# Reordering of the mixer's memory-key blocks, attention evacuations, convolution taps and output transposes across the tensor, scalar and vector engines

A Trainium2 kernel in raw Bass, reviewed for correctness before it was run.

## The reference

~~~python
import jax, jax.numpy as jnp
from jax import lax
import numpy as np
D_MODEL = 1024
BATCH = 1
SEQ = 256
DEPTH = 2
ATT_HEADS = 4
D_ATT = D_MODEL // 2
ATT_DV = D_ATT // ATT_HEADS
ATT_DK = ATT_DV // 2
CC_CH = D_MODEL // 4
CC_GROUPS = 4
CC_K = 31
SC_CH = D_MODEL // 4
SC_K = 3
D_MIX = D_ATT + CC_CH + SC_CH
Q_COLS = ATT_HEADS * 2 * ATT_DK
K_COLS = ATT_HEADS * 2 * ATT_DK
V_COLS = ATT_HEADS * ATT_DV
CC_COLS = 2 * CC_CH
SC_COLS = 3 * SC_CH
D_IN = Q_COLS + K_COLS + V_COLS + CC_COLS + SC_COLS
D_FF = ((8 * D_MODEL // 3 + 255) // 256) * 256
MEM_LEN = 256
XA_HEADS = 4
XA_HD = D_MODEL // XA_HEADS
Q_BLOCK = 128
EPS = 1e-6
kernel_name = "hymba_style_diffattn_conformer_shortconv_hybrid"
def rms_norm(x, g):
    xf = x.astype(jnp.float32)
    y = xf * lax.rsqrt(jnp.mean(xf * xf, axis=-1, keepdims=True) + EPS)
    return (y * g.astype(jnp.float32)).astype(x.dtype)
def layer_norm(x, g, b):
    xf = x.astype(jnp.float32)
    mu = jnp.mean(xf, axis=-1, keepdims=True)
    var = jnp.mean(jnp.square(xf - mu), axis=-1, keepdims=True)
    y = (xf - mu) * lax.rsqrt(var + EPS)
    return (y * g.astype(jnp.float32) + b.astype(jnp.float32)).astype(x.dtype)
def swiglu(h, w_gate, w_up, w_down):
    return (jax.nn.silu(h @ w_gate) * (h @ w_up)) @ w_down
def causal_depthwise_conv(u, w):
    k_w, c = w.shape
    return lax.conv_general_dilated(
        u, w[:, None, :].astype(u.dtype), window_strides=(1,), padding=[(k_w - 1, 0)],
        dimension_numbers=("NWC", "WIO", "NWC"), feature_group_count=c)
def diff_attention(q, k, v, lam, slopes):
    b, t = q.shape[0], q.shape[1]
    n_blocks = t // Q_BLOCK
    kpos = jnp.arange(t)
    scale = ATT_DK ** -0.5
    def block(i):
        start = i * Q_BLOCK
        qb = lax.dynamic_slice_in_dim(q, start, Q_BLOCK, axis=1)
        s = jnp.einsum("bqhcd,bkhcd->bhcqk", qb, k).astype(jnp.float32) * scale
        dist = (start + jnp.arange(Q_BLOCK))[:, None] - kpos[None, :]
        bias = -slopes[:, None, None] * dist.astype(jnp.float32)[None]
        s = jnp.where((dist >= 0)[None, None, None], s + bias[None, :, None], -jnp.inf)
        p = jax.nn.softmax(s, axis=-1)
        a = p[:, :, 0] - lam * p[:, :, 1]
        return jnp.einsum("bhqk,bkhd->bqhd", a.astype(v.dtype), v)
    out = lax.map(block, jnp.arange(n_blocks))
    return jnp.moveaxis(out, 0, 1).reshape(b, t, ATT_HEADS, ATT_DV)
def setup_inputs(seed: int = 0) -> dict:
    key = jax.random.key(seed)
    ks = iter(jax.random.split(key, 40))
    def nrm(shape, scale):
        return jax.random.normal(next(ks), shape, jnp.float32) * scale
    def gain(shape):
        return 1.0 + nrm(shape, 0.02)
    L, D, F = DEPTH, D_MODEL, D_FF
    return {
        "x": nrm((BATCH, SEQ, D), 1.0),
        "mem": nrm((BATCH, MEM_LEN, D), 1.0),
        "ffn1_norm": gain((L, D)),
        "ffn1_w_gate": nrm((L, D, F), D ** -0.5),
        "ffn1_w_up": nrm((L, D, F), D ** -0.5),
        "ffn1_w_down": nrm((L, F, D), F ** -0.5),
        "mix_norm": gain((L, D)),
        "w_in": nrm((L, D, D_IN), D ** -0.5),
        "lam_q1": nrm((L, ATT_DK), 0.1),
        "lam_k1": nrm((L, ATT_DK), 0.1),
        "lam_q2": nrm((L, ATT_DK), 0.1),
        "lam_k2": nrm((L, ATT_DK), 0.1),
        "diff_subln": gain((L, ATT_DV)),
        "cc_dw": nrm((L, CC_K, CC_CH), CC_K ** -0.5),
        "cc_dw_b": nrm((L, CC_CH), 0.01),
        "cc_ln_g": gain((L, CC_CH)),
        "cc_ln_b": nrm((L, CC_CH), 0.01),
        "sc_dw": nrm((L, SC_K, SC_CH), SC_K ** -0.5),
        "w_out": nrm((L, D_MIX, D), D_MIX ** -0.5),
        "xa_norm": gain((L, D)),
        "mem_norm": gain((L, D)),
        "xa_wq": nrm((L, D, XA_HEADS * XA_HD), D ** -0.5),
        "xa_wkv": nrm((L, D, 2 * XA_HEADS * XA_HD), D ** -0.5),
        "xa_wo": nrm((L, XA_HEADS * XA_HD, D), D ** -0.5),
        "ffn2_norm": gain((L, D)),
        "ffn2_w_gate": nrm((L, D, F), D ** -0.5),
        "ffn2_w_up": nrm((L, D, F), D ** -0.5),
        "ffn2_w_down": nrm((L, F, D), F ** -0.5),
        "final_norm": gain((D,)),
    }
def reference(x, mem, ffn1_norm, ffn1_w_gate, ffn1_w_up, ffn1_w_down, mix_norm, w_in,
              lam_q1, lam_k1, lam_q2, lam_k2, diff_subln, cc_dw, cc_dw_b, cc_ln_g, cc_ln_b,
              sc_dw, w_out, xa_norm, mem_norm, xa_wq, xa_wkv, xa_wo, ffn2_norm, ffn2_w_gate,
              ffn2_w_up, ffn2_w_down, final_norm):
    b, t, _ = x.shape
    slopes = 2.0 ** (-8.0 * jnp.arange(1, ATT_HEADS + 1, dtype=jnp.float32) / ATT_HEADS)
    for l in range(DEPTH):
        x = x + 0.5 * swiglu(rms_norm(x, ffn1_norm[l]), ffn1_w_gate[l], ffn1_w_up[l], ffn1_w_down[l])
        z = rms_norm(x, mix_norm[l]) @ w_in[l]
        zq, zk, zv, zc, zs = jnp.split(
            z, np.cumsum([Q_COLS, K_COLS, V_COLS, CC_COLS])[:].tolist(), axis=-1)
        lam_init = 0.8 - 0.6 * float(np.exp(-0.3 * l))
        lam = (jnp.exp(jnp.sum(lam_q1[l].astype(jnp.float32) * lam_k1[l].astype(jnp.float32)))
               - jnp.exp(jnp.sum(lam_q2[l].astype(jnp.float32) * lam_k2[l].astype(jnp.float32)))
               + lam_init)
        q = zq.reshape(b, t, ATT_HEADS, 2, ATT_DK)
        k = zk.reshape(b, t, ATT_HEADS, 2, ATT_DK)
        v = zv.reshape(b, t, ATT_HEADS, ATT_DV)
        o_att = diff_attention(q, k, v, lam, slopes)
        o_att = (rms_norm(o_att, diff_subln[l]) * (1.0 - lam_init)).reshape(b, t, D_ATT)
        ca, cg = jnp.split(zc, 2, axis=-1)
        u = ca * jax.nn.sigmoid(cg)
        u = causal_depthwise_conv(u, cc_dw[l]) + cc_dw_b[l]
        o_cc = jax.nn.silu(layer_norm(u, cc_ln_g[l], cc_ln_b[l]))
        gb, gc, hs = jnp.split(zs, 3, axis=-1)
        o_sc = gb * causal_depthwise_conv(gc * hs, sc_dw[l])
        x = x + jnp.concatenate([o_att, o_cc, o_sc], axis=-1) @ w_out[l]
        hq = (rms_norm(x, xa_norm[l]) @ xa_wq[l]).reshape(b, t, XA_HEADS, XA_HD)
        kv = rms_norm(mem, mem_norm[l]) @ xa_wkv[l]
        mk, mv = jnp.split(kv.reshape(b, MEM_LEN, 2, XA_HEADS, XA_HD), 2, axis=2)
        mk, mv = mk[:, :, 0], mv[:, :, 0]
        s = jnp.einsum("bqhd,bmhd->bhqm", hq, mk).astype(jnp.float32) * (XA_HD ** -0.5)
        p = jax.nn.softmax(s, axis=-1).astype(mv.dtype)
        o = jnp.einsum("bhqm,bmhd->bqhd", p, mv).reshape(b, t, XA_HEADS * XA_HD)
        x = x + o @ xa_wo[l]
        x = x + 0.5 * swiglu(rms_norm(x, ffn2_norm[l]), ffn2_w_gate[l], ffn2_w_up[l], ffn2_w_down[l])
    return rms_norm(x, final_norm)
_drawn_inputs = setup_inputs
def setup_inputs(seed=0):
    import zlib
    import numpy as np
    out = dict(_drawn_inputs(seed))
    spreads = {}
    factors = {'ffn1_norm': 3.739,
     'lam_q1': 3.103,
     'lam_k2': 2.801,
     'diff_subln': 4.854,
     'cc_dw_b': 7.347,
     'cc_ln_g': 6.607,
     'cc_ln_b': 8.0,
     'xa_norm': 8.0,
     'mem_norm': 8.0,
     'ffn2_norm': 6.05,
     'final_norm': 2.745}
    for name, (base, spread) in spreads.items():
        noise = np.random.default_rng([zlib.crc32(name.encode()), seed]).standard_normal(out[name].shape)
        drawn = base * np.exp(spread * noise) if base else spread * noise
        out[name] = __import__('jax').numpy.asarray(drawn.astype(out[name].dtype))
    for name, factor in factors.items():
        out[name] = (out[name] * factor).astype(out[name].dtype)
    return out
~~~

## The kernel before

This version passed the check below.

Parts that the change does not touch are left out, as marked.

~~~python
from contextlib import ExitStack
import concourse.bass as bass
from concourse import mybir
F32 = mybir.dt.float32
F32R = mybir.dt.float32r
BF16 = mybir.dt.bfloat16
ALU = mybir.AluOpType
ACT = mybir.ActivationFunctionType
AX_X = mybir.AxisListType.X
P = 128
EPS = 1e-6
NORMS = ("ffn1_norm", "mix_norm", "xa_norm", "ffn2_norm", "mem_norm")
D, T, L, F = 1024, 256, 2, 2816
HEADS, DK, DV = 4, 64, 128
CC, KC, KS = 256, 31, 3
XH, XD = 4, 256
KD = D // P
TT = T // P
N = 512
CF = P
STEPS = F // CF
LAST = STEPS - 1
BLOCK = 2048
RING = 3 * BLOCK
LOADS = 16
SLOTS_H = 4
OUT_ORDER = (3, 2, 0, 1)
AHEAD = 0
PIECES = ((0, 4),)
FFN_BLOCKS = 3 * STEPS
MIDDLE = 11 + 8 + 4 + 4 + 4
NB = 2 * FFN_BLOCKS + MIDDLE
NIN, NKV, NOUT, NQ, NO = 13, 8, 4, 6, 4
X_PARTS = ((0, 1), (1, 2), (2, 4), (4, 6), (6, 8))
# ... lines 35 to 63 left out
RING_BLOCKS = [((l,) + name, width) for l in range(L) for name, width in layer_blocks(l)]
INDEX = {name: i for i, (name, width) in enumerate(RING_BLOCKS)}
# ... lines 66 to 74 left out
PLACE, BEFORE = ring_places()
TRANSFERS = [2 if (name[1] == "q" and name[2] >= 4) or (name[1] == "in" and name[2] in (7, 8)) or (
# ... lines 77 to 79 left out
A_PAIR = (1, 0, 2, 3)
A_CC, A_SC, A_ATT = 0, 2, 4
C_GAIN = 0
C_SUB = C_GAIN + 8 * len(NORMS)
C_CCW = C_SUB + 1
C_CCB = C_CCW + 2 * KC
C_LNG = C_CCB + 2
C_LNB = C_LNG + 2
C_SCW = C_LNB + 2
C_LAM = C_SCW + 2 * KS
C_INIT = C_LAM + 4 * DK
C_REST = C_INIT + 1
NPAR = C_REST + 1
K_ID = 0
K_MEAN = K_ID + P
K_DIST = K_MEAN + P
NCONST = K_DIST + TT * T
MASKED = 1e30
# ... lines 98 to 107 left out
def hymba_kernel(nc, x_d, mem_d, memT_d, w_d, par_d, const_d, fin_d, out_d):
    ctx = ExitStack()
    with ctx:
        def sb(name, shape, dt=F32):
            return ctx.enter_context(nc.sbuf_tensor(name, shape, dt))
        def sem(name):
            return ctx.enter_context(nc.semaphore(name))
        def overlay(first, second):
            with nc.sbuf_tensor(*first) as early:
                pass
            return early, ctx.enter_context(nc.sbuf_tensor(*second))
# ... lines 119 to 204 left out
        GG = ctx.enter_context(nc.psum_tensor("G", [P, 4, N], F32))
        G = [GG[:, i, :] for i in range(4)]
        DD = ctx.enter_context(nc.psum_tensor("D", [P, 4, N], F32))
        DB = [DD[:, i, :] for i in range(4)]
# ... lines 209 to 239 left out
        s_bc = sem("rinv_in_psum")
        s_rbc = sem("rinv_broadcast")
        s_tail = sem("tail_copied")
        s_sum = sem("gate_up_summed")
        s_gu = sem("gate_up_scaled")
        s_silu = sem("silu_ready")
        s_h = sem("h_ready")
        s_hhi = sem("hT_hi_ready")
        s_hlo = sem("hT_lo_ready")
        s_piece = sem("last_piece_summed")
        s_end = sem("last_x_updated")
        s_sqr = sem("last_squares_ready")
        s_bias = sem("last_bias_ready")
        s_root = sem("last_root_ready")
        s_recip = sem("last_rinv_ready")
        s_gained = sem("x_times_final_gain")
        s_fin = [sem(f"final_ready{i}") for i in range(4)]
        s_mhi = sem("mem_hi_ready")
        s_mlo = sem("mem_lo_ready")
        conv_pe = signals("conv_pe", ["uT", "sT", "gbT", "mean", "var"])
        conv_act = signals("conv_act", ["sig", "uT", "gbc", "sT", "gbT", "sc0", "acchi", "schi", "sqhi", "std",
                                        "cchi"])
        conv_dve = signals("conv_dve", ["u", "gch", "sc", "acc", "acclo", "sq", "sclo", "sqlo", "norm", "cclo"])
        att_pe = signals("att_pe", "kT0 kT1 S0 S1 S2 aT0 pv0 aT1 pv1 aT2 pv2 oT0 oT1".split())
        att_act = signals("att_act", ("q0 q1 k kT v elam exp0 kv0 kv1 aT0 exp1 kv2 o0 sso0 kv3 aT1 exp2 on0 kv4 aT2 o1 kv5 "
                                      "oT0 oT1").split())
        att_dve = signals("att_dve", ("lam2 qlo0 qlo1 klo max0 max1 lam a0 kvlo0 kvlo1 max2 a1 kvlo2 a2 kvlo3 kvlo4 sso1 kvlo5 on1 "
                                      "oT0 oT1").split())
        att_pool = signals("att_pool", ["bias", "ro0", "ro1"])
        xa_pe = signals("xa_pe", "q0 S0 S1 pT0 pT1 pv0 S2 pv1 S3 pT2 pT3 pv2 pv3".split())
        xa_act = signals("xa_act", "hq0 hq1 exp0 exp1 hq2 pT0 hq3 pT1 oT0 oT1 exp2 exp3 pT2 pT3 oT2 oT3".split())
        xa_dve = signals("xa_dve", "hq0 hq1 max0 p0 max1 p1 pT0 hq2 hq3 pT1 oT0 max2 oT1 p2 max3 p3 pT2 pT3 oT2 oT3".split())
        SCALE = DK ** -0.5
        XSCALE = XD ** -0.5
        GROUPS = ((0, 0, 4), (1, 0, 2), (1, 2, 2))
        SLOPES = [2.0 ** (-8.0 * (h + 1) / HEADS) for h in range(HEADS)]
        def part(i):
            return slice(PLACE[i], PLACE[i] + RING_BLOCKS[i][1])
        def heads(l, stage):
            return [i for i, ((bl, bs, n), _) in enumerate(RING_BLOCKS)
                    if (bl, bs) == (l, stage) and (n in (0, 1, 2, 3) if stage in ("in", "q") else n[0] == "gu" and n[1] < 2)]
        def after_ffn(l, f):
            return heads(l, "in") if f == 0 else heads(l + 1, "ffn1") if l + 1 < L else []
        def last_of(l, stage):
            n = {"ffn1": ("last",), "ffn2": ("last",), "out": NOUT - 1, "o": NO - 1}[stage]
            return INDEX[l, stage, n]
        LAST_STAGES = ("ffn1", "out", "o", "ffn2")
        FACTORS = (0.5, 1.0, 1.0, 0.5)
        ENDS = ((0, 0, N), (0, N, D), (1, 0, N), (1, N, D))
# ... lines 289 to 307 left out
        STORED = ((0, 0, N), (0, N, D), (1, 0, 3 * P), (1, 3 * P, D))
# ... lines 309 to 319 left out
        K_BANKS = (DD[:, 2:4, :], GG[:, 0:2, :])
        def pair(bank):
            return bank[:, :].rearrange("p (k t) -> p k t", k=2)
        HQ = (GG[:, 0:2, :], GG[:, 2:4, :], DD[:, 0:2, :], DD[:, 2:4, :])
        XA_S = G
        XA_PT = (G[2], G[3], G[0], G[1])
        XA_O = G
        S_BANKS = (DD[:, 0:2, :], GG[:, 0:2, :], GG[:, 2:4, :])
        Q_BANKS = (GG[:, 2:4, :], GG[:, 0:2, :])
        AT, PV = DB[0], DB[1]
        MEAN, VAR = G[2], G[3]
# ... lines 331 to 456 left out
        def _(act):
            A = nc.scalar.activation
# ... lines 459 to 535 left out
            def memory_hi(l, k):
                act.wait_ge(s_mraw, 16 * l + 16)
                act.wait_ge(s_par, 16 * l + 16)
                A(m_hi[:, k, :], m_raw[:, k, :], ACT.Copy, scale=gain("mem_norm", k)).then_inc(s_mhi, 1)
            def memory_squares(t):
                act.drain()
# ... lines 542 to 580 left out
            def mixer(l):
                def q_hi(ch):
                    act.wait_ge(s_blk, INDEX[l, "in", 0] + 8 + ch)
                    A(qk_hi[:, 2 * ch:2 * ch + 2, :], Q_BANKS[ch][:, :, 0:T], ACT.Copy
                      ).then_inc(att_act.sem, att_act.one(f"q{ch}"))
                norm_start(4 * l + 1)
                split(l, "in", 4)
# ... lines 588 to 590 left out
                for t in range(TT):
                    last = A(sig[:, t, :], G[t][:, CC:2 * CC], ACT.Sigmoid, scale=rinv[:, t:t + 1])
                last.then_inc(conv_act.sem, conv_act.one("sig"))
                split(l, "in", 6)
                act.wait_ge(conv_pe.sem, conv_pe.at(l, "uT"))
                A(u_pad[:, :, KC - 1:], DB[0][:, :].rearrange("p (c t) -> p c t", c=2), ACT.Copy
                  ).then_inc(conv_act.sem, conv_act.one("uT"))
                if l == 0:
                    act.wait_ge(s_mbc, 1)
                    A(rmem_bc[:, :], DB[3][:, 0:T], ACT.Copy, scale=float(CC)).then_inc(s_mrbc, 1)
                split(l, "in", 7)
                act.wait_ge(s_blk, INDEX[l, "in", 0] + 6)
                for t in range(TT):
                    last = A(gbc[:, t, :], G[2 + t][:, :], ACT.Copy, scale=rinv[:, t:t + 1])
                last.then_inc(conv_act.sem, conv_act.one("gbc"))
                split(l, "in", 8)
                split(l, "in", 9)
                q_hi(0)
                act.wait_ge(conv_pe.sem, conv_pe.at(l, "sT"))
                A(s_pad[:, :, KS - 1:], DB[1][:, :].rearrange("p (c t) -> p c t", c=2), ACT.Copy
                  ).then_inc(conv_act.sem, conv_act.one("sT"))
                act.wait_ge(conv_pe.sem, conv_pe.at(l, "gbT"))
                A(gbT[:, :, :], DB[2][:, :].rearrange("p (c t) -> p c t", c=2), ACT.Copy
                  ).then_inc(conv_act.sem, conv_act.one("gbT"))
                act.drain()
                for c in range(2):
                    last = A(accs[:, c, :], s_pad[:, c, 0:T], ACT.Copy, scale=col(C_SCW + c * KS))
                last.then_inc(conv_act.sem, conv_act.one("sc0"))
                split(l, "in", 10)
                q_hi(1)
# ... lines 621 to 623 left out
                for t in range(TT):
                    last = A(zqk[:, 1, t, :], G[2 + t][:, :], ACT.Copy, scale=rinv[:, t:t + 1])
                last.then_inc(att_act.sem, att_act.one("k"))
                split(l, "kv", 0)
                split(l, "kv", 1)
                for b in range(2):
                    act.wait_ge(att_pe.sem, att_pe.at(l, f"kT{b}"))
                    last = A(qk_hi[:, HEADS + 2 * b:HEADS + 2 * b + 2, :], pair(DB[1 + b]), ACT.Copy)
                last.then_inc(att_act.sem, att_act.one("kT"))
                act.wait_ge(s_blk, INDEX[l, "in", 0] + 13)
                for t in range(TT):
                    last = A(v_sb[:, t, :], G[t][:, :], ACT.Copy, scale=rinv[:, t:t + 1])
                last.then_inc(att_act.sem, att_act.one("v"))
                act.wait_ge(att_dve.sem, att_dve.at(l, "lam2"))
                A(elam[:, :], lam2[:, :], ACT.Exp).then_inc(att_act.sem, att_act.one("elam"))
                act.wait_ge(s_rmem, 1)
                def exp(g):
                    t, _, n = GROUPS[g]
                    W = P * (t + 1)
# ... lines 643 to 645 left out
                    for c in range(2):
                        for i in range(n):
                            w = slice(i * W, (i + 1) * W)
                            at = slice(c * n + i, c * n + i + 1)
                            last = A(e_pair[:, c, w], s_groups[g][:, c, w], ACT.Exp, scale=qscale[:, t:t + 1], bias=nmx[:, g, at],
                                     accum_out=den[:, at])
                    last.then_inc(att_act.sem, att_act.one(f"exp{g}"))
                def aT_copy(g):
                    act.wait_ge(att_pe.sem, att_pe.at(l, f"aT{g}"))
                    A(probT[:, :, :], AT[:, :].rearrange("p (k t) -> p k t", k=4), ACT.Copy
                      ).then_inc(att_act.sem, att_act.one(f"aT{g}"))
                def o_copy(t):
                    act.wait_ge(att_pe.sem, att_pe.at(l, ("pv0", "pv2")[t]))
                    for h in range(HEADS):
                        last = A(o_sb[:, h, :], PV[:, h * DV:(h + 1) * DV], ACT.Copy, scale=rsum[:, t, h:h + 1])
                    last.then_inc(att_act.sem, att_act.one(f"o{t}"))
                def k_hi(i):
                    act.wait_ge(s_blk, INDEX[l, "kv", 0] + i + 1)
                    A(kx_hi[:, 2 * i:2 * i + 2, :], K_BANKS[i % 2][:, :, 0:T], ACT.Copy
                      ).then_inc(att_act.sem, att_act.one(f"kv{i}"))
                def v_hi(ch):
                    act.wait_ge(s_blk, INDEX[l, "kv", 0] + 2 * ch + 2)
                    for b in range(2):
                        last = A(vx_hi[:, b, (ch - 2) * N:(ch - 1) * N], kv_banks(ch)[b][:, :], ACT.Copy,
                                 scale=rmem[:, b:b + 1])
                    last.then_inc(att_act.sem, att_act.one(f"kv{ch + 2}"))
                split(l, "kv", 2)
                exp(0)
                k_hi(0)
                split(l, "kv", 3)
                k_hi(1)
                aT_copy(0)
                exp(1)
                split(l, "kv", 4)
                k_hi(2)
                o_copy(0)
                act.drain()
                for h in range(HEADS):
                    last = A(on_sb[:, 0, h, :], o_sb[:, h, :], ACT.Square, accum_out=sso[:, 0, h:h + 1])
                last.then_inc(att_act.sem, att_act.one("sso0"))
                split(l, "kv", 5)
                k_hi(3)
                aT_copy(1)
                exp(2)
                act.wait_ge(conv_dve.sem, conv_dve.at(l, "acc"))
                A(a_hi[:, A_ATT:A_ATT + 2, :], acc[:, :, :], ACT.Copy).then_inc(conv_act.sem, conv_act.one("acchi"))
                split(l, "kv", 6)
                act.wait_ge(att_pool.sem, att_pool.at(l, "ro0"))
                for h in range(HEADS):
                    last = A(on_sb[:, 0, h, :], o_sb[:, h, :], ACT.Copy, scale=ro[:, 0, h:h + 1])
                last.then_inc(att_act.sem, att_act.one("on0"))
                split(l, "kv", 7)
                act.wait_ge(conv_dve.sem, conv_dve.at(l, "sc"))
                A(a_hi[:, A_SC:A_SC + 2, :], accs[:, :, :], ACT.Copy).then_inc(conv_act.sem, conv_act.one("schi"))
                act.wait_ge(conv_dve.sem, conv_dve.at(l, "sq"))
                A(a_hi[:, A_ATT + 2:, :], sq[:, :, :], ACT.Copy).then_inc(conv_act.sem, conv_act.one("sqhi"))
                v_hi(2)
                aT_copy(2)
                split(l, "out", 0)
                act.wait_ge(conv_pe.sem, conv_pe.at(l, "var"))
                A(std[:, :], VAR[:, 0:T], ACT.Sqrt, bias=eps[:, 0:1]).then_inc(conv_act.sem, conv_act.one("std"))
                split(l, "out", 1)
                o_copy(1)
                act.wait_ge(conv_dve.sem, conv_dve.at(l, "norm"))
                for c in range(2):
                    A(sq[:, c, :], acc[:, c, :], ACT.Silu, scale=col(C_LNG + c), bias=col(C_LNB + c))
                act.drain()
                A(a_hi[:, A_CC:A_CC + 2, :], sq[:, :, :], ACT.Copy).then_inc(conv_act.sem, conv_act.one("cchi"))
                v_hi(3)
                def o_hi(t):
                    act.wait_ge(att_pe.sem, att_pe.at(l, f"oT{t}"))
                    A(a_hi[:, A_ATT:, tok(t)], G[2 + t][:, :].rearrange("p (h t) -> p h t", h=HEADS), ACT.Copy,
                      scale=gsub[:, 0:1]).then_inc(att_act.sem, att_act.one(f"oT{t}"))
                split(l, "out", 2)
                o_hi(0)
# ... lines 721 to 726 left out
            def cross(l):
# ... lines 728 to 730 left out
                def hq_hi_part(h):
                    if h == 0:
                        act.wait_ge(xa_pe.sem, xa_pe.at(l, "q0"))
                    else:
                        act.wait_ge(s_blk, INDEX[l, "q", 0] + 3 + h)
                    A(hq_hi[:, 2 * h:2 * h + 2, :], HQ[h][:, :, 0:T], ACT.Copy).then_inc(xa_act.sem, xa_act.one(f"hq{h}"))
                def exp(h):
                    act.wait_ge(xa_dve.sem, xa_dve.at(l, f"max{h}"))
                    for t in range(TT):
                        last = A(e_sb[:, h % 2, t, :], s_sb[:, t, 0:T], ACT.Exp, bias=nmx[:, 0, 2 * (h % 2) + t:2 * (h % 2) + t + 1],
                                 accum_out=den[:, 2 * (h % 2) + t:2 * (h % 2) + t + 1])
                    last.then_inc(xa_act.sem, xa_act.one(f"exp{h}"))
                def pT_hi(h):
                    act.wait_ge(xa_pe.sem, xa_pe.at(l, f"pT{h}"))
                    A(p_hi[:, 2 * (h % 2):2 * (h % 2) + 2, :], pair(XA_PT[h]), ACT.Copy
                      ).then_inc(xa_act.sem, xa_act.one(f"pT{h}"))
                def oT_hi(h):
                    act.wait_ge(xa_pe.sem, xa_pe.at(l, f"pv{h}"))
                    A(a_hi[:, 2 * h:2 * h + 2, :], pair(XA_O[h]), ACT.Copy).then_inc(xa_act.sem, xa_act.one(f"oT{h}"))
                hq_hi_part(0)
                hq_hi_part(1)
# ... lines 752 to 785 left out
            def scaled(i):
                t, lo, hi = STORED[i]
                act.wait_ge(s_recip, t + 1)
                act.wait_ge(s_gained, t + 1)
                A(y[:, t, lo:hi], y[:, t, lo:hi], ACT.Copy, scale=rinv[:, t:t + 1]).then_inc(s_fin[i], 1)
            for p, (t, lo, hi) in enumerate(ENDS):
                act.drain()
# ... lines 793 to 806 left out
        def _(dve):
            V = nc.vector
# ... lines 809 to 814 left out
            def a_lo_part(q, ks):
                for k in ks:
                    dve.wait_ge(s_ahi, 8 * q + k + 1)
                    V.scalar_tensor_tensor(a_lo[:, k, :], xT(k, q), gain(NORMS[q % 4], k),
                                           a_hi[:, k, :].bitcast(F32), ALU.mult, ALU.subtract).then_inc(s_alo, 1)
            def x_update(n, factor):
                for t in range(TT):
# ... lines 822 to 948 left out
            def mixer(l):
# ... lines 950 to 964 left out
                dve.wait_ge(s_rinv, l * 4 + 2)
                dve.wait_ge(conv_act.sem, conv_act.at(l, "sig"))
                for t in range(TT):
                    last = V.scalar_tensor_tensor(u_sb[:, t, :], G[t][:, 0:CC], rinv[:, t:t + 1], sig[:, t, :],
                                                  ALU.mult, ALU.mult)
                last.then_inc(conv_dve.sem, conv_dve.one("u"))
                split(l, "in", 6)
                def taps(ks):
                    for n, j in enumerate(ks):
                        to = (acc, acc2)[j % 2]
# ... lines 975 to 985 left out
                def short_conv():
                    dve.wait_ge(conv_act.sem, conv_act.at(l, "sc0"))
                    for j in range(1, KS):
                        for c in range(2):
# ... lines 990 to 992 left out
                    V.tensor_tensor(accs[:, :, :], accs[:, :, :], gbT[:, :, :], ALU.mult
                                    ).then_inc(conv_dve.sem, conv_dve.one("sc"))
                dve.wait_ge(conv_act.sem, conv_act.at(l, "uT"))
                taps(range(0, 3))
                split(l, "in", 7)
                taps(range(3, 8))
                split(l, "in", 8)
                dve.wait_ge(conv_act.sem, conv_act.at(l, "gbc"))
                dve.wait_ge(s_blk, INDEX[l, "in", 0] + 7)
                for t in range(TT):
                    last = V.scalar_tensor_tensor(gch[:, t, :], G[t][:, 0:CC], rinv[:, t:t + 1],
                                                  gbc[:, t, CC:2 * CC], ALU.mult, ALU.mult)
                last.then_inc(conv_dve.sem, conv_dve.one("gch"))
                taps(range(8, 9))
                split(l, "in", 9)
                taps(range(9, 13))
                def q_lo(ch):
                    dve.wait_ge(att_act.sem, att_act.at(l, f"q{ch}"))
                    h = slice(2 * ch, 2 * ch + 2)
                    V.tensor_tensor(qk_lo[:, h, :], Q_BANKS[ch][:, :, 0:T], qk_hi[:, h, :].bitcast(F32), ALU.subtract)
                    dve.drain()
                    V.tensor_tensor(qk_lo[:, h, :], Q_BANKS[ch][:, :, T:], qk_lo[:, h, :].bitcast(F32), ALU.add
                                    ).then_inc(att_dve.sem, att_dve.one(f"qlo{ch}"))
                def k_lo():
                    dve.wait_ge(att_act.sem, att_act.at(l, "kT"))
                    for b in range(2):
                        h = slice(HEADS + 2 * b, HEADS + 2 * b + 2)
                        last = V.tensor_tensor(qk_lo[:, h, :], pair(DB[1 + b]), qk_hi[:, h, :].bitcast(F32), ALU.subtract)
                    last.then_inc(att_dve.sem, att_dve.one("klo"))
                q_lo(0)
                short_conv()
                for n in range(3):
                    split(l, "in", 10 + n)
                    if n == 0:
                        q_lo(1)
                    taps(range((13, 17, 21)[n], (17, 21, 24)[n]))
                split(l, "kv", 0)
                taps(range(24, 26))
                k_lo()
                split(l, "kv", 1)
                def kx_lo_part(i):
                    dve.wait_ge(att_act.sem, att_act.at(l, f"kv{i}"))
                    k = slice(2 * i, 2 * i + 2)
                    V.tensor_tensor(kx_lo[:, k, :], K_BANKS[i % 2][:, :, 0:T], kx_hi[:, k, :].bitcast(F32), ALU.subtract)
                    dve.drain()
                    V.tensor_tensor(kx_lo[:, k, :], K_BANKS[i % 2][:, :, T:], kx_lo[:, k, :].bitcast(F32), ALU.add
                                    ).then_inc(att_dve.sem, att_dve.one(f"kvlo{i}"))
                def vx_lo_part(ch):
                    dve.wait_ge(att_act.sem, att_act.at(l, f"kv{ch + 2}"))
                    for b in range(2):
                        w = slice((ch - 2) * N, (ch - 1) * N)
                        last = V.scalar_tensor_tensor(vx_lo[:, b, w], kv_banks(ch)[b][:, :], rmem[:, b:b + 1],
                                                      vx_hi[:, b, w].bitcast(F32), ALU.mult, ALU.subtract)
                    last.then_inc(att_dve.sem, att_dve.one(f"kvlo{ch + 2}"))
                def scores(g):
                    t, h0, n = GROUPS[g]
                    W = P * (t + 1)
                    dve.wait_ge(att_pe.sem, att_pe.at(l, f"S{g}"))
                    if g == 0:
                        dve.wait_ge(att_pool.sem, att_pool.at(l, "bias"))
                    if (l, g) == (0, 0):
                        dve.wait_ge(s_const, 16)
                    dist = const[:, K_DIST + t * T:K_DIST + t * T + W].rearrange("p (c w) -> p c w", c=1
                                                                                 ).to_broadcast([P, 2, W])
                    for i in range(n):
# ... lines 1058 to 1065 left out
                def combine(g):
                    t, h0, n = GROUPS[g]
                    W = P * (t + 1)
                    dve.wait_ge(att_act.sem, att_act.at(l, f"exp{g}"))
                    V.reciprocal(rden[:, 0:n], den[:, n:2 * n])
                    V.reciprocal(rsum[:, t, h0:h0 + n], den[:, 0:n])
# ... lines 1072 to 1079 left out
                def o_squares(t):
                    dve.wait_ge(att_act.sem, att_act.at(l, f"o{t}"))
                    for h in range(HEADS):
                        last = V.scalar_tensor_tensor(on_sb[:, t, h, :], o_sb[:, h, :], 1.0, o_sb[:, h, :],
# ... lines 1084 to 1091 left out
                scores(1)
                dve.wait_ge(att_act.sem, att_act.at(l, "elam"))
                V.scalar_tensor_tensor(lam[:, :], elam[:, 0:1], col(C_INIT), elam[:, 1:2], ALU.add, ALU.subtract
                                       ).then_inc(att_dve.sem, att_dve.one("lam"))
# ... lines 1096 to 1107 left out
                V.tensor_tensor(acc[:, :, :], acc[:, :, :], acc2[:, :, :], ALU.add
                                ).then_inc(conv_dve.sem, conv_dve.one("acc"))
                combine(2)
                dve.wait_ge(conv_act.sem, conv_act.at(l, "acchi"))
                V.tensor_tensor(a_lo[:, A_ATT:A_ATT + 2, :], acc[:, :, :], a_hi[:, A_ATT:A_ATT + 2, :].bitcast(F32),
                                ALU.subtract).then_inc(conv_dve.sem, conv_dve.one("acclo"))
                kx_lo_part(3)
                split(l, "kv", 6)
# ... lines 1116 to 1119 left out
                V.tensor_tensor(sq[:, :, :], acc[:, :, :], acc[:, :, :], ALU.mult
                                ).then_inc(conv_dve.sem, conv_dve.one("sq"))
                dve.wait_ge(conv_act.sem, conv_act.at(l, "schi"))
                V.tensor_tensor(a_lo[:, A_SC:A_SC + 2, :], accs[:, :, :], a_hi[:, A_SC:A_SC + 2, :].bitcast(F32),
                                ALU.subtract).then_inc(conv_dve.sem, conv_dve.one("sclo"))
                dve.wait_ge(conv_act.sem, conv_act.at(l, "sqhi"))
                V.tensor_tensor(a_lo[:, A_ATT + 2:, :], sq[:, :, :], a_hi[:, A_ATT + 2:, :].bitcast(F32),
                                ALU.subtract).then_inc(conv_dve.sem, conv_dve.one("sqlo"))
                split(l, "kv", 7)
                vx_lo_part(2)
                split(l, "out", 0)
                dve.wait_ge(conv_act.sem, conv_act.at(l, "std"))
                V.reciprocal(std[:, :], std[:, :])
                dve.drain()
                for c in range(2):
                    last = V.tensor_tensor(acc[:, c, :], acc[:, c, :], std[:, :], ALU.mult)
                last.then_inc(conv_dve.sem, conv_dve.one("norm"))
                split(l, "out", 1)
                o_squares(1)
                vx_lo_part(3)
                dve.wait_ge(conv_act.sem, conv_act.at(l, "cchi"))
                V.tensor_tensor(a_lo[:, A_CC:A_CC + 2, :], sq[:, :, :],
                                a_hi[:, A_CC:A_CC + 2, :].bitcast(F32), ALU.subtract
                                ).then_inc(conv_dve.sem, conv_dve.one("cclo"))
                o_norm(1)
                def o_lo(t):
                    dve.wait_ge(att_act.sem, att_act.at(l, f"oT{t}"))
                    V.scalar_tensor_tensor(a_lo[:, A_ATT:, tok(t)], G[2 + t][:, :].rearrange("p (h t) -> p h t", h=HEADS),
                                           gsub[:, 0:1], a_hi[:, A_ATT:, tok(t)].bitcast(F32), ALU.mult, ALU.subtract
# ... lines 1149 to 1272 left out
        def _(pe):
            M = nc.tensor.matmul
            TR = nc.tensor.transpose
# ... lines 1276 to 1419 left out
            def ffn(l, f):
# ... lines 1421 to 1442 left out
                def rinv_broadcast():
                    pe.wait_ge(s_diag, 2 * l + f + 1)
                    M(DB[0][:, 0:T], mean_r[:, :], diag_hi, start=True, stop=False)
                    M(DB[0][:, 0:T], mean_r[:, :], diag_lo, start=False, stop=True).then_inc(s_bc, 1)
                if q:
                    rinv_broadcast()
# ... lines 1449 to 1476 left out
            def mixer(l):
                first_blocks(l, 4 * l + 1)
                wide(l, "in", 4, a_hi, a_lo, G[2:4], range(4))
                pe.wait_ge(conv_dve.sem, conv_dve.at(l, "u"))
                transpose_pairs(lambda t, i: u_sb[:, t, i * P:(i + 1) * P], [DB[0]], conv_pe, ["uT"])
                if l == 0:
# ... lines 1483 to 1487 left out
                wide(l, "in", 6, a_hi, a_lo, G[0:2], range(8), cols=CC)
                pe.wait_ge(conv_act.sem, conv_act.at(l, "gbc"))
                def self_queries(ch):
                    whi, wlo = weights(INDEX[l, "in", 7 + ch])
                    head_columns(a, whi, wlo, (0, 1), (G[2:4], G[0:2])[ch], range(KD), T).then_inc(s_blk, 1)
                self_queries(0)
                pe.wait_ge(conv_dve.sem, conv_dve.at(l, "gch"))
                transpose_pairs(lambda t, i: gch[:, t, i * P:(i + 1) * P], [DB[1]], conv_pe, ["sT"])
                transpose_pairs(lambda t, i: gbc[:, t, i * P:(i + 1) * P], [DB[2]], conv_pe, ["gbT"])
# ... lines 1497 to 1501 left out
                wide(l, "in", 11, a_hi, a_lo, G[0:2], range(4))
                pe.wait_ge(conv_act.sem, conv_act.at(l, "gbT"))
                pe.wait_ge(att_act.sem, att_act.at(l, "k"))
                transpose_pairs(lambda t, i: zqk[:, 1, t, i * P:(i + 1) * P], [DB[1], DB[2]], att_pe, ["kT0", "kT1"])
                wide(l, "in", 12, a_hi, a_lo, G[0:2], range(4, 8))
                PRODUCTS = ((qk_hi, qk_hi), (qk_hi, qk_lo), (qk_lo, qk_hi))
                def S(g):
                    t, h0, n = GROUPS[g]
                    W = P * (t + 1)
                    if g == 1:
                        pe.wait_ge(att_act.sem, att_act.at(l, "v"))
                    for i in range(n):
                        for m, (q, k) in enumerate(PRODUCTS):
# ... lines 1515 to 1525 left out
                def pv(g):
                    t, h0, n = GROUPS[g]
                    pe.wait_ge(att_act.sem, att_act.at(l, f"aT{g}"))
                    if g == 1:
                        pe.wait_ge(att_act.sem, att_act.at(l, "o0"))
                    for i in range(n):
                        d = slice((h0 + i) * DV, (h0 + i + 1) * DV)
# ... lines 1533 to 1540 left out
                def moment(event, k, bank):
                    pe.wait_ge(conv_dve.sem, conv_dve.at(l, {"mean": "acclo", "var": "sqlo"}[event]))
                    for c in range(2):
                        M(bank[:, 0:T], mean_r[:, :], a_hi[:, k + c, :], start=c == 0, stop=False)
                        last = M(bank[:, 0:T], mean_r[:, :], a_lo[:, k + c, :], start=False, stop=c == 1)
                    last.then_inc(conv_pe.sem, conv_pe.one(event))
                BETWEEN = {5: lambda: moment("mean", A_ATT, MEAN), 6: lambda: moment("var", A_ATT + 2, VAR)}
                def kv(i):
                    if i == 1:
                        pe.wait_ge(att_dve.sem, att_dve.at(l, "max1"))
                    if i in (2, 3, 4, 6):
                        pe.wait_ge(att_dve.sem, att_dve.at(l, f"kvlo{(0, 0, 0, 1, 2, 0, 3)[i]}"))
                    if (l, i) == (0, 0):
                        pe.wait_ge(s_mrbc, 1)
                    if i < 4:
                        whi, wlo = weights(INDEX[l, "kv", i])
                        head_columns(m, whi, wlo, (0, 1), (DB[2:4], G[0:2])[i % 2], range(KD), T).then_inc(s_blk, 1)
                        return
                    wide(l, "kv", i, m_hi, m_lo, kv_banks(i // 2), range(4 * (i % 2), 4 * (i % 2) + 4),
                         between=BETWEEN.get(i))
                kv(0)
                kv(1)
                aT(0)
                kv(2)
                pv(0)
                kv(3)
                aT(1)
                kv(4)
                pv(1)
                kv(5)
                aT(2)
                kv(6)
                pv(2)
                kv(7)
                def out(i, between=None):
                    k = 2 * A_PAIR[i]
                    down(l, "out", i, a_hi, a_lo, (k, k + 1), False, between=between)
                def columns_free():
                    pe.wait_ge(att_dve.sem, att_dve.at(l, "kvlo4"))
                def o_transposes(t):
                    norms = (att_act, att_dve)[t]
                    pe.wait_ge(norms.sem, norms.at(l, f"on{t}"))
                    for h in range(HEADS):
                        last = TR(G[2 + t][:, h * P:(h + 1) * P], on_sb[:, t, h, :], ident)
                    last.then_inc(att_pe.sem, att_pe.one(f"oT{t}"))
                pe.wait_ge(conv_dve.sem, conv_dve.at(l, "sclo"))
                k = 2 * A_PAIR[0]
                pe.wait_ge(att_act.sem, att_act.at(l, "o1"))
                first_down(l, "out", 0, a_hi, a_lo, (k, k + 1), columns_free)
                o_transposes(0)
                pe.wait_ge(conv_dve.sem, conv_dve.at(l, "cclo"))
                out(1, between=lambda: o_transposes(1))
                pe.wait_ge(att_dve.sem, att_dve.at(l, "oT1"))
                out(2)
                k = 2 * A_PAIR[3]
                last_down(4 * l + 1, a_hi, a_lo, (k, k + 1))
            def cross(l):
                pe.wait_ge(att_dve.sem, att_dve.at(l, "kvlo5"))
                first_queries(l, 4 * l + 2)
                def S(h):
                    pe.wait_ge(xa_dve.sem, xa_dve.at(l, f"hq{h}"))
                    for t in range(TT):
                        out = XA_S[h][:, t * T:(t + 1) * T]
                        for k in range(2 * h, 2 * h + 2):
                            M(out, hq_hi[:, k, tok(t)], kx_hi[:, k, :], start=(t, k) == (0, 2 * h), stop=False)
                            M(out, hq_hi[:, k, tok(t)], kx_lo[:, k, :], start=False, stop=False)
                            last = M(out, hq_lo[:, k, tok(t)], kx_hi[:, k, :], start=False, stop=(t, k) == (1, 2 * h + 1))
                    last.then_inc(xa_pe.sem, xa_pe.one(f"S{h}"))
                def pT(h):
                    pe.wait_ge(xa_dve.sem, xa_dve.at(l, f"p{h}"))
                    if h >= 2:
                        pe.wait_ge(xa_dve.sem, xa_dve.at(l, f"oT{h - 2}"))
                    for t in range(TT):
                        for k in range(2):
                            last = TR(XA_PT[h][:, k * T + t * P:k * T + (t + 1) * P],
                                      e_sb[:, h % 2, t, k * P:(k + 1) * P], ident)
                    last.then_inc(xa_pe.sem, xa_pe.one(f"pT{h}"))
                def pv(h):
# ... lines 1619 to 1627 left out
                    last.then_inc(xa_pe.sem, xa_pe.one(f"pv{h}"))
                def o(h, between=None):
                    pe.wait_ge(xa_dve.sem, xa_dve.at(l, f"oT{h}"))
                    down(l, "o", h, a_hi, a_lo, (2 * h, 2 * h + 1), h == 0, between=between)
# ... lines 1632 to 1655 left out
def kernel(**inputs):
# ... lines 1657 to 1736 left out
    args = [nc.dram_tensor(k, v.shape, F32, kind="ExternalInput").ap() for k, v in arrays.items()]
    out = nc.dram_tensor("out_dram", (T, D), F32, kind="ExternalOutput").ap()
# ... lines 1739 to 1742 left out
~~~

## The change

The change re-interleaves the mixer so that the tensor engine issues memory key/value blocks back to back (`kv(2)`, `kv(3)`, then `kv(4)`, `kv(5)`) while other engines prepare the attention probabilities. The scalar engine evacuates `k_hi(3)` before `o_copy(0)` and defers the head-norm squares until after `exp(2)` and the convolution's high part. The vector engine moves one convolution tap behind `k_lo` and a weight split. Both output transposes now run before the second `out` block instead of one running inside it.

~~~diff
--- before.py
+++ after.py
@@ -260,9 +260,9 @@
         conv_act = signals("conv_act", ["sig", "uT", "gbc", "sT", "gbT", "sc0", "acchi", "schi", "sqhi", "std",
                                         "cchi"])
         conv_dve = signals("conv_dve", ["u", "gch", "sc", "acc", "acclo", "sq", "sclo", "sqlo", "norm", "cclo"])
         att_pe = signals("att_pe", "kT0 kT1 S0 S1 S2 aT0 pv0 aT1 pv1 aT2 pv2 oT0 oT1".split())
-        att_act = signals("att_act", ("q0 q1 k kT v elam exp0 kv0 kv1 aT0 exp1 kv2 o0 sso0 kv3 aT1 exp2 on0 kv4 aT2 o1 kv5 "
+        att_act = signals("att_act", ("q0 q1 k kT v elam exp0 kv0 kv1 aT0 exp1 kv2 kv3 o0 aT1 exp2 sso0 on0 kv4 aT2 o1 kv5 "
                                       "oT0 oT1").split())
         att_dve = signals("att_dve", ("lam2 qlo0 qlo1 klo max0 max1 lam a0 kvlo0 kvlo1 max2 a1 kvlo2 a2 kvlo3 kvlo4 sso1 kvlo5 on1 "
                                       "oT0 oT1").split())
         att_pool = signals("att_pool", ["bias", "ro0", "ro1"])
@@ -677,19 +677,19 @@
                 aT_copy(0)
                 exp(1)
                 split(l, "kv", 4)
                 k_hi(2)
+                split(l, "kv", 5)
+                k_hi(3)
                 o_copy(0)
+                aT_copy(1)
+                exp(2)
+                act.wait_ge(conv_dve.sem, conv_dve.at(l, "acc"))
+                A(a_hi[:, A_ATT:A_ATT + 2, :], acc[:, :, :], ACT.Copy).then_inc(conv_act.sem, conv_act.one("acchi"))
                 act.drain()
                 for h in range(HEADS):
                     last = A(on_sb[:, 0, h, :], o_sb[:, h, :], ACT.Square, accum_out=sso[:, 0, h:h + 1])
                 last.then_inc(att_act.sem, att_act.one("sso0"))
-                split(l, "kv", 5)
-                k_hi(3)
-                aT_copy(1)
-                exp(2)
-                act.wait_ge(conv_dve.sem, conv_dve.at(l, "acc"))
-                A(a_hi[:, A_ATT:A_ATT + 2, :], acc[:, :, :], ACT.Copy).then_inc(conv_act.sem, conv_act.one("acchi"))
                 split(l, "kv", 6)
                 act.wait_ge(att_pool.sem, att_pool.at(l, "ro0"))
                 for h in range(HEADS):
                     last = A(on_sb[:, 0, h, :], o_sb[:, h, :], ACT.Copy, scale=ro[:, 0, h:h + 1])
@@ -1026,11 +1026,12 @@
                     if n == 0:
                         q_lo(1)
                     taps(range((13, 17, 21)[n], (17, 21, 24)[n]))
                 split(l, "kv", 0)
-                taps(range(24, 26))
+                taps(range(24, 25))
                 k_lo()
                 split(l, "kv", 1)
+                taps(range(25, 26))
                 def kx_lo_part(i):
                     dve.wait_ge(att_act.sem, att_act.at(l, f"kv{i}"))
                     k = slice(2 * i, 2 * i + 2)
                     V.tensor_tensor(kx_lo[:, k, :], K_BANKS[i % 2][:, :, 0:T], kx_hi[:, k, :].bitcast(F32), ALU.subtract)
@@ -1561,21 +1562,21 @@
                 kv(0)
                 kv(1)
                 aT(0)
                 kv(2)
+                kv(3)
                 pv(0)
-                kv(3)
                 aT(1)
                 kv(4)
+                kv(5)
                 pv(1)
-                kv(5)
                 aT(2)
                 kv(6)
                 pv(2)
                 kv(7)
-                def out(i, between=None):
+                def out(i):
                     k = 2 * A_PAIR[i]
-                    down(l, "out", i, a_hi, a_lo, (k, k + 1), False, between=between)
+                    down(l, "out", i, a_hi, a_lo, (k, k + 1), False)
                 def columns_free():
                     pe.wait_ge(att_dve.sem, att_dve.at(l, "kvlo4"))
                 def o_transposes(t):
                     norms = (att_act, att_dve)[t]
@@ -1587,10 +1588,11 @@
                 k = 2 * A_PAIR[0]
                 pe.wait_ge(att_act.sem, att_act.at(l, "o1"))
                 first_down(l, "out", 0, a_hi, a_lo, (k, k + 1), columns_free)
                 o_transposes(0)
+                o_transposes(1)
                 pe.wait_ge(conv_dve.sem, conv_dve.at(l, "cclo"))
-                out(1, between=lambda: o_transposes(1))
+                out(1)
                 pe.wait_ge(att_dve.sem, att_dve.at(l, "oT1"))
                 out(2)
                 k = 2 * A_PAIR[3]
                 last_down(4 * l + 1, a_hi, a_lo, (k, k + 1))
~~~

## The check

The check is the build for the chip, then a run in the instruction-level simulator with its race detector on. The run must end, and the outputs must be finite and agree with the reference within bounds. The ways it can end:

A. it passes
B. a data race: two accesses to the same memory (SBUF, PSUM or DRAM) that nothing orders, a PSUM bank conflict among them
C. a semaphore race: a wait that different increments can meet, or an increment or clear that is not ordered with a wait and can change what the wait sees
D. deadlock or hang: instructions wait on each other for ever, whether the build finds the cycle, the simulator stops, or the run times out
E. NaN or inf turns up in an output or on the way
F. wrong values: finite, but they differ from the reference by more than the check allows
G. a read of memory that was never written or still holds another tile's data, or an access out of bounds
H. the build refuses the kernel: no space, an operand or instruction that the hardware rules do not allow, or a check of the builder such as low-precision accumulation
I. the chip stops the program with an error

## The review, before the run

**Event numbering, scalar engine.** `att_act` is a count, so its name list must match issue order. The new code issues exp0, kv0, kv1, aT0, exp1, kv2, kv3, o0, aT1, exp2, sso0, on0, kv4, aT2, o1, kv5. The edited list reads the same. `acchi` belongs to `conv_act` and still falls between `sc0` and `schi`. The order of `att_pe` is still aT0 pv0 aT1 pv1 aT2 pv2 oT0 oT1. `att_dve` is untouched, since taps signal nothing there. `s_blk` counts weight blocks, and the kv blocks keep their order among themselves.

**Implied orderings lost.** kv3 no longer implies o0 or sso0, and aT1 and exp2 no longer imply sso0.
- `o_sb` is still read by `on0`, later than sso0 in both versions, so nobody could have reused it on the strength of those waits.
- `on_sb[:, 0]` is rewritten only after `ro0`, which needs sso0.
- `act.drain()` still stands between `o_copy(0)` and the squares.

**Deadlock, first half.**
- `kv(3)` needs kvlo1, hence kv1, which the scalar engine signals before it waits on anything from pv0.
- `k_hi(3)` waits for `kv(3)`, now ahead of pv0, and `o_copy(0)` then waits for pv0. This has no cycle.
- The scalar split of kv 5 follows `k_hi(2)`, so kv 2 has finished. A three-block ring then has its slot free.

**Deadlock, `kv(5)`.** Its `between` waits for acclo, and it now precedes `pv(1)` and `aT(2)`.
- acclo needs a2, acc and acchi.
- On the scalar side that means o0, aT1 and exp2. On the tensor side it means pv0 and aT1, both before `kv(4)`.
- Nothing visible on that chain needs pv1 or aT2.
- sso0 then lets Pool produce `ro0`, and `on0` follows before the `schi`/`sqhi` that `kv(6)` needs through sqlo.

**PSUM banks.**
- `kv(3)` writes G[0:2] behind kvlo1.
- `kv(4)` waits for kvlo2 and `kv(6)` for kvlo3, the last readers of the two `K_BANKS`.
- `pv(0)` precedes `aT(1)` and waits for the aT0 copy, so DB[0] is free.
- `pv(1)` waits for o0 before rewriting DB[1].
- MEAN in G[2] is written after acclo, which follows max2, so S2 has been read.

**`probT`.** `aT_copy(1)` waits for aT1, which the tensor engine issues after pv0, so the old contents have been consumed.

**Output transposes.**
- `o_transposes(1)` writes G[3], which is also VAR. It waits for on1, which follows `norm`, which waits for `std`, the last read of VAR.
- on1 depends on sso1, ro1, kv5 and cchi, and none of these needs `out(1)`. Waiting for it before `out(1)` therefore costs time at most.
- `out(1)` reads a_hi rows 0–1 while `o_hi` writes rows 4–7.
- `down` is still called with `between` in `o(h)`, so dropping the argument in `out` is compatible.

**Taps.** Tap 24 adds to `acc` and tap 25 to `acc2`. Each tap is still issued once and in order. Tap 25 depends on tap 23, and now more instructions stand between them. The drain rule inside `taps` is not shown and may use `n`. One-tap calls already exist (`range(8, 9)`), followed by a call starting at an odd tap, so a call of length one is a proven form. Tap 27 depends on tap 25; the visible order suggests that scores work follows tap 25, which gives more separation.

**Numerics and uninitialised reads.** Operands and each accumulation order are the same. `sso` and `ro` are still written before use.

**Least trusted place.** The omitted drain logic in `taps` and the omitted Pool order come first. A hidden Pool task behind `ro0` that exp2 or acc needed would deadlock now that sso0 is late. The visible `att_pool` list (bias, ro0, ro1) does not suggest one.

Chances: A 0.90, B 0.04, C 0.01, D 0.03, E 0.003, F 0.007, G 0.003, H 0.005, I 0.002.

Forecast: A.

## The result

The version passed the check.

## An earlier try

An earlier version of this change failed with a data race:

~~~text
RaceCondition: Single-core race (core 0)
READ(gch) without proper synchronization with prior op WRITE(gch) which is Activation instruction #215, but this READ is only synchronized with Activation instructions through #213.
Prior Instruction I-1206 : ACT Activation wait:S[att_pe]>=7 out=[dt.float32@gch_set:[[512, 128], [1, 128]]] in=[dt.float32@D_set+512:[[2048, 128], [1, 128]], 0, dt.float32@rsum_set:[[8, 128], [1, 1]], 0] func=ActivationFunctionType.Copy 
Current Instruction I-1220 : ACT Activation out=[dt.float32@on_sb_set:[[1024, 128], [1, 128]], dt.float32@sso_set:[[8, 128], [1, 1]]] in=[dt.float32@gch_set:[[512, 128], [1, 128]], 0, 1, 0] func=ActivationFunctionType.Square 
~~~

From that version to this one:

~~~diff
--- before.py
+++ after.py
@@ -679,18 +679,19 @@
                 split(l, "kv", 4)
                 k_hi(2)
                 split(l, "kv", 5)
                 k_hi(3)
                 o_copy(0)
                 aT_copy(1)
                 exp(2)
                 act.wait_ge(conv_dve.sem, conv_dve.at(l, "acc"))
                 A(a_hi[:, A_ATT:A_ATT + 2, :], acc[:, :, :], ACT.Copy).then_inc(conv_act.sem, conv_act.one("acchi"))
+                act.drain()
                 for h in range(HEADS):
                     last = A(on_sb[:, 0, h, :], o_sb[:, h, :], ACT.Square, accum_out=sso[:, 0, h:h + 1])
                 last.then_inc(att_act.sem, att_act.one("sso0"))
                 split(l, "kv", 6)
                 act.wait_ge(att_pool.sem, att_pool.at(l, "ro0"))
                 for h in range(HEADS):
                     last = A(on_sb[:, 0, h, :], o_sb[:, h, :], ACT.Copy, scale=ro[:, 0, h:h + 1])
                 last.then_inc(att_act.sem, att_act.one("on0"))
                 split(l, "kv", 7)
~~~

## Which parts matter

Each of these was run through the same check:

- the change without its part at lines 264 to 264 (from `att_act = signals("att_act", ("q0 q1 k kT v elam exp0 kv0 kv1 aT0 exp1`) of the kernel before: was refused by the build ("AssertionError: kv3 /   line 782, in _: mixer(l) /   line 682, in mixer: k_hi(3)")
- the change without its part at lines 681 to 682 (from `o_copy(0)`) of the kernel before: was refused by the build ("AssertionError: o0 /   line 776, in _: mixer(l) /   line 681, in mixer: o_copy(0)")
- the change without its part at lines 686 to 691 (from `split(l, "kv", 5)`) of the kernel before: was refused by the build ("AssertionError: kv3 /   line 788, in _: mixer(l) /   line 693, in mixer: k_hi(3)")

## Why

The one-line difference between the failing try and this version decides the main point. The scalar engine writes `o_sb` in `o_copy(0)` and reads it back in the `ACT.Square` loop. Between them now stand `aT_copy(1)`, `exp(2)` and the `acchi` copy. This version also has `act.drain()` directly before the squares; the try did not, and was refused as a race.

**What the tool message names.** The prior instruction waits for `S[att_pe]>=7`. `pv0` is the seventh name in the `att_pe` list, and `o_copy` waits for `pv0`. Its scale is `rsum_set` and its output is `gch_set`, so `o_sb` lies in the memory named `gch`. The current instruction is a Square into `on_sb_set` and `sso_set`. It was ordered with scalar instructions only through #213, and the write is #215.

**Why the work in between did not order them.** An ordering without a drain needs a scalar wait before the squares that passes through the completion of `o_copy(0)`: the engine's own wait for `o0` or for the event of a later scalar activation, or a signal that rests on another engine's wait for one of these. No visible scalar wait in the mixer is on `att_act` itself. The visible tensor wait for `o0` is in `pv`, under `if g == 1:`. `pv(1)` comes after `aT(1)`, so the `aT1` that `aT_copy(1)` waits for does not carry `o0`. No visible vector wait before `acc` names `o0` or a later `att_act` event either. The PSUM page of the Trainium skill says a drain waits until the engine is fully idle, which closes the gap.

**Event numbers.** The `att_act` list must follow issue order, which is now `kv2 kv3 o0 aT1 exp2 sso0 on0`. Three runs show that the build enforces this:
- With the old list it stopped with `AssertionError: kv3`.
- Without the lines inserted around `o_copy(0)`, the early `k_hi(3)` among them, it stopped with `AssertionError: o0`.
- With the old block left in as well, `k_hi(3)` came a second time and it stopped with `AssertionError: kv3`.

A misplaced event is therefore caught when the kernel is built. A lost drain is not; the race detector caught it.

**The earlier `kv(5)`.** The tensor order is `pv(0)`, `aT(1)`, `kv(4)`, `kv(5)`, `pv(1)`. `kv(5)` carries `moment("mean", ...)`, which waits for `acclo`. On the vector engine `acclo` follows `combine(2)`, which waits for `exp2`, and waits for `acchi`. On the scalar engine both follow `aT_copy(1)`. The tensor engine has issued `aT(1)` by then, so the chain ends. Had `kv(5)` gone before `aT(1)`, the tensor engine would hold at `acclo` while the scalar engine held at `aT1` (not run).

**PSUM reuse.** `kv(3)` waits for `kvlo1`, `kv(4)` for `kvlo2` and `kv(6)` for `kvlo3`. `pv(1)` still waits for `o0` before it writes `PV`, that is `DB[1]`.

**Both transposes before `out(1)`.** `o_transposes(1)` waits for `on1`. In the `att_dve` list `on1` follows `kvlo5`, and on the vector engine `o_norm(1)` follows `norm`, which waited for `std`, the read of `VAR` in `G[3]`. No visible step towards `on1` waits for `out(1)`, so the earlier wait closes no cycle.

**Taps.** Tap 24 goes to `acc` and tap 25 to `acc2`, by `(acc, acc2)[j % 2]`. Each is still issued once.

**Not settled.** The tensor reorder, the tap split and the transpose move were not run apart from the rest. The bodies of `split`, `aT`, `taps`, `down` and the Pool code are left out; for them only the pass of the whole version speaks. Which wait gave the bound #213 is not shown.

## On a chip

The Trainium skill's VectorE page measured stale same-engine reads on trn2 without a semaphore, a ScalarE accumulator used as the next scale among them, and found one intervening vector instruction enough to remove the vector case. The failing try had several scalar instructions between its write and its read, so whether it would give wrong data on a chip is not run. Nothing shown reports a chip run of the passing version.

## The review in hindsight

The forecast was right. The deciding step was under the lost orderings: "`act.drain()` still stands between `o_copy(0)` and the squares." That is the very line whose absence made the earlier try fail. The review also recounted the `att_act` list against issue order, which the three refused builds confirm as necessary. It walked `kv(5)` back through `acclo`, `acchi`, `exp2` and `aT1` to tensor work issued earlier.

The drain got a single line, which is enough for this version, since the drain orders the pair whether or not a semaphore path from `o0` returns to the scalar engine; the review did not look for such a path. The least trusted places were named as `taps` and the Pool order. The visible code already showed a write and a read on one engine, moved apart, with nothing else visible but the drain to order them.

## What to carry to other kernels

When a producer and a consumer on one engine are moved apart, check that the drain between them survives the move. Do not take other instructions placed in between, even with waits of their own, as ordering the pair: trace whether one of those waits depends on the producer's completion. Where the builder asserts the order of event names it catches a stale list; in these runs a missing drain came to light only in the race detector.
